# A change to a kernel

A Trainium2 kernel in raw Bass. Each change is traced through the code before it is run; then its result is given, and at the end why.

## The inputs

From the reference program:

~~~python
D_MODEL = 2048
BATCH = 1
SEQ = 512
DEPTH = 1
DEC_BATCH = 8
DEC_SEQ = 1
PAST_LEN = 4096
PAGE_SIZE = 128
EPS = 1e-6
NEG_INF = -1e30
MIX_WIDTH = D_MODEL
A_GROUPS = 4
A_DIM = 128
A_WIDTH = A_GROUPS * A_DIM
CHUNK = 128
B_HEADS = 16
B_KV_HEADS = 2
B_HEAD_DIM = 64
GQA = B_HEADS // B_KV_HEADS
B_WIDTH = B_HEADS * B_HEAD_DIM
B_KV_WIDTH = B_KV_HEADS * B_HEAD_DIM
WINDOW = 128
N_BUCKETS = 32
MAX_DISTANCE = 128
C_HEADS = 4
C_QK_DIM = 64
C_V_DIM = 128
C_QK_WIDTH = C_HEADS * C_QK_DIM
C_WIDTH = C_HEADS * C_V_DIM
MLSTM_CHUNK = 64
IN_SPLITS = (A_WIDTH, A_WIDTH, B_WIDTH, B_KV_WIDTH, B_KV_WIDTH,
             C_QK_WIDTH, C_QK_WIDTH, C_WIDTH, C_WIDTH, C_HEADS, C_HEADS)
IN_WIDTH = sum(IN_SPLITS)
IN_OFFSETS = tuple(int(o) for o in np.cumsum(IN_SPLITS)[:-1])
D_FF = 5632
CONV_W = 3
kernel_name = "hybrid_sgu_swa_mlstm_convffn_step"
~~~

The reference program's inputs, by name, type and shape:

~~~text
x_prompt: float32 [1, 512, 2048]
x_sample: float32 [8, 1, 2048]
cache_swa_k: float32 [1, 8, 128, 2, 64]
cache_swa_v: float32 [1, 8, 128, 2, 64]
state_mlstm_C: float32 [1, 8, 4, 64, 128]
state_mlstm_n: float32 [1, 8, 4, 64]
state_mlstm_m: float32 [1, 8, 4]
state_ffn_conv: float32 [1, 8, 2, 11264]
rel_bias: float32 [32, 16]
norm1: float32 [1, 2048]
w_in: float32 [1, 2048, 3848]
a_v_gain: float32 [1, 512]
a_spatial_w: float32 [1, 4, 128, 128]
a_spatial_b: float32 [1, 4, 128]
b_q_gain: float32 [1, 64]
b_k_gain: float32 [1, 64]
b_sinks: float32 [1, 16]
c_gate_bias: float32 [1, 8]
c_h_gain: float32 [1, 512]
w_out: float32 [1, 2048, 2048]
norm2: float32 [1, 2048]
w_up: float32 [1, 2048, 11264]
ffn_conv_w: float32 [1, 3, 11264]
ffn_conv_b: float32 [1, 11264]
w_down: float32 [1, 5632, 2048]
~~~

## The kernel

This version passes the check below. Parts that the changes do not touch are left out, as marked.

~~~python
from contextlib import ExitStack
import numpy as np
import concourse.bass as bass
from concourse import mybir
F32 = mybir.dt.float32
F32R = mybir.dt.float32r
ACT = mybir.ActivationFunctionType
ALU = mybir.AluOpType
AX_X = mybir.AxisListType.X
P = 128
D = 2048
KC = D // P
T = 512
S = 8
N = T + S
NH = N // 2
NB = T // P
EPS = 1e-6
NEG = -1e30
IN_W = 3848
FF = 5632
F2 = 2 * FF
FC = FF // P
GC = 4
NG = FC // GC
WINDOW = 128
NBUCKET = 32
Z_CQ, Z_CK, Z_CV, Z_AV, Z_BK, Z_BV, Z_BQ, Z_CO, Z_AU, Z_N = 0, 2, 4, 8, 12, 13, 14, 22, 26, 30
COL_C, COL_AV, COL_BK, COL_BQ, COL_AU, COL_G = 2304, 512, 2048, 1024, 0, 3840
SLICE0 = 11
K_ORDER = [4 * c + k for k in range(4) for c in range(4)]
U_OUT = Z_N
U_FFN = U_OUT + KC
U_GRP = 2 * GC
# ... lines 35 to 41 stand in the diff
Q_AT = [sum(PIECES_OF[:m]) for m in range(GC + 1)]
L_AT = [sum(LOWS_OF[:m]) for m in range(GC + 1)]
S_AT = [sum(SEVEN[:m]) for m in range(GC + 1)]
Q_DOWN, L_DOWN = Q_AT[GC], L_AT[GC]
Q_GRP = 4 * U_GRP + Q_DOWN
L_GRP = 4 * U_GRP + L_DOWN
Q_FFN = 4 * U_FFN + 4 * U_GRP - Q_GRP
L_FFN = 4 * U_FFN + 4 * U_GRP - L_GRP
Q_LAST = Q_FFN + (NG - 1) * Q_GRP
L_LAST = L_FFN + (NG - 1) * L_GRP
def bucket_of(dist):
    n = max(dist, 0)
    if n < NBUCKET // 2:
        return n
    large = NBUCKET // 2 + int(np.float32(np.log(np.float32(n) / np.float32(16))) / np.log(8.0) * 16)
    return min(large, NBUCKET - 1)
def bucket_table():
    e = np.zeros((NBUCKET + 1, 384), np.float32)
    for w in range(384):
        dist = 255 - w
        e[bucket_of(dist) if 0 <= dist < WINDOW else NBUCKET, w] = 1.0
    return e
def hybrid_layer(nc, io):
    ctx = ExitStack()
    base = (nc.sbuf_base + 31) // 32 * 32
    limit = nc.sbuf_usable_end // 32 * 32
    class Region:
        def __init__(self, start, size):
            self.start, self.end, self.at = start, start + size, start
        def again(self):
            return Region(self.start, self.end - self.start)
        def take(self, name, shape, dt=F32):
            size = int(np.prod(shape[1:])) * 4
            size = (size + 31) // 32 * 32
            assert self.at + size <= self.end, (name, self.at + size - self.end)
            t = nc.alloc_sbuf_tensor_at(name, shape, dt, offset=self.at)
            self.at += size
            return t
    ACTB = 2 * KC * N * 4
    XB = KC * N * 4
    keep = Region(base, limit - base - 2 * ACTB - XB)
    r_act = Region(keep.end, ACTB)
    r_z = Region(r_act.end, ACTB)
    r_x = Region(r_z.end, XB)
    ident = keep.take("ident", [P, P])
    ones = keep.take("ones", [P, P])
    pairones = keep.take("pairones", [P, P])
    causal = keep.take("causal", [P, P])
    r_rows = Region(keep.at, P * 4)
    vrow = keep.take("vrow", [48, P])
    rowsel = r_rows.take("rowsel", [P, P])
    vecs = keep.take("vecs", [P, 48])
    G1, G2, GAV, GCH, GBQ, GBK = 0, 16, 32, 36, 40, 41
    sel_at = keep.at
    sel = keep.take("sel", [4, 4, P])
    rs1 = keep.take("rs1", [P, N])
    r_rs2 = Region(keep.at, N * 4)
    rs2 = keep.take("rs2", [P, N])
    ws = r_rs2.again().take("ws", [P, 4, P])
    wst = r_rs2.again().take("wst", [P, 4, P])
    small = keep.take("small", [P, 64])
    gbi = keep.take("gbi", [4, 1])
    gbf = keep.take("gbf", [36, 1])
    gain2 = keep.take("gain2", [P, 2])
    raw = keep.take("raw", [P, 2, KC * P])
    whi = keep.take("whi", [P, 4, 4, P], F32R)
    wlo = keep.take("wlo", [P, 4, 4, P], F32R)
    act_hi = r_act.take("act_hi", [P, KC, N], F32R)
    act_lo = r_act.take("act_lo", [P, KC, N], F32R)
    z0 = r_z.again()
    xtok = z0.take("xtok", [P, 5, D])
    xjunk = z0.take("xjunk", [P, D])
    wg_raw = z0.take("wg_raw", [P, KC, S])
    rel33 = z0.take("rel33", [33, 16])
    hot = z0.take("hot", [33, 384])
    brow = z0.take("brow", [16, 384])
    wgs = z0.take("wgs", [P, KC, 32])
    gsel = z0.take("gsel", [P, 36])
    gsum = z0.take("gsum", [P, N])
    z1 = r_z.again()
    zT = z1.take("zT", [P, Z_N, N])
    z2 = r_z.again()
    h2_hi = z2.take("h2_hi", [P, KC, N], F32R)
    h2_lo = z2.take("h2_lo", [P, KC, N], F32R)
    xT = r_x.take("xT", [P, KC, N])
    ctx.enter_context(nc.allow_non_contiguous_dma(reason="small states, a few hundred elements"))
    ps = ctx.enter_context(nc.psum_tensor("ps", [P, 8, 512], F32))
    spill = nc.dram_tensor("x_spill", [P, KC * N], F32, kind="Internal").ap()
    BR = 32
    BIAS_PITCH = (BR + 1) * 384
    bias_rows = nc.dram_tensor("bias_rows", [16, BR + 1, 384], F32, kind="Internal").ap()
    def sem(name):
        return ctx.enter_context(nc.semaphore(name))
    out_done = sem("out_done")
    stores = [0]
    def stored():
        stores[0] += 16
        return 16
    raw_in = [sem("raw_in0"), sem("raw_in1")]
    w_hi = sem("w_hi")
    w_lo = sem("w_lo")
    w_used = sem("w_used")
    z_free = sem("z_free")
    chain_v, chain_a, chain_p = sem("chain_v"), sem("chain_a"), sem("chain_p")
    x_in = [sem(f"x_in{i}") for i in range(5)]
    vec_in, misc_in, wg_in = sem("vec_in"), sem("misc_in"), sem("wg_in")
    const_made = sem("const_made")
    x_tr, x_ev_a, x_ev_v = sem("x_tr"), sem("x_ev_a"), sem("x_ev_v")
    vec_tr, vec_ev, rs_diag, rs_mm, rs_ready = (sem(n) for n in ("vec_tr", "vec_ev", "rs_diag", "rs_mm", "rs_ready"))
    var_v, var_a = sem("var_v"), sem("var_a")
    h_hi, h_lo = sem("h_hi"), sem("h_lo")
    wg_ready, g_part, g_copied, g_mm = (sem(n) for n in ("wg_ready", "g_part", "g_copied", "g_mm"))
    spilled = sem("spilled")
    def qslot(t, k):
        return t[:, k, :, :]
    def rawq(k, s):
        return raw[:, s, :].rearrange("p (c k n) -> p c k n", c=4, k=4)[:, :, k, :]
    def pair(b):
        return ps[:, b:b + 2, 0:NH]
    def halves(ap):
        return ap.rearrange("p (h n) -> p h n", h=2)
    w_in, w_out, w_up, w_down = io["w_in"], io["w_out"], io["w_up"], io["w_down"]
    def cols_of(w, col):
        return w[:, bass.ds(col, P)].rearrange("(c p) n -> p c n", p=P)
    def down_of(row, m):
        return w_down[bass.ds(row, GC * P), 512 * m:512 * m + 512].rearrange("(c p) n -> p c n", p=P)
    def unit_dst(u, down):
        if down:
            return raw[:, u, :].rearrange("p (c n) -> p c n", c=GC)
        return raw[:, u, :].rearrange("p (c n) -> p c n", c=KC)
# ... lines 172 to 178 stand in the diff
        return PRODUCTS[p][0] if SEVEN[m] else (BANK_A, BANK_C)[p % 2]
    def last_use(m, p):
        for q in range(Q_AT[m] + p - 1, -1, -1):
            m2 = max(x for x in range(GC) if Q_AT[x] <= q)
            if down_bank(m2, q - Q_AT[m2]) == down_bank(m, p):
                return q
        return None
    def low_index(p):
        return p if p < P_LOW else p - 1
    def raw_block(slot, r, k):
        return raw[:, slot, :].rearrange("p (s i g r n) -> p s r i g n", s=2, i=2, g=2, r=2)[:, k, r]
    def four(t):
        return t.rearrange("p (i g n) -> p i g n", i=2, g=2)
    def down_weights(p, slot):
        if WEIGHTS[p][0] == "s":
            return four(sums[:, WEIGHTS[p][1], :])
        return raw_block(slot, WEIGHTS[p][1], WEIGHTS[p][2])
    def ring(t, k):
        return t[:, k, :, :].rearrange("p (i g) n -> p i g n", i=2)
    def e_half(t, j):
        return t[:, :, E_SLOT[j], :]
    block = ctx.enter_context(nc.Block())
    r_ssq = Region(keep.at, 2 * N * 4)
    ssq = keep.take("ssq", [P, 2, N])
    rs_end = keep.at
    bbc = r_ssq.again().take("bbc", [P, 4, P])
    v8 = r_ssq.take("v8", [8, 512])
    k8 = r_ssq.take("k8", [8, 256])
    ssum = rs1
    cX = r_x.again()
    gi = cX.take("gi", [4, 8, N])
    cH = Region(gi_start := r_x.start, 6 * N * 4)
    gf = nc.alloc_sbuf_tensor_at("gf", [36, 4, N], F32, offset=gi_start)
    dmat = cH.take("dmat", [P, 1280])
    pmat = cH.take("pmat", [P, 1280])
    tmpm = cH.take("tmpm", [P, T])
    vtok = cX.take("vtok", [P, NB, 4, P + 1])
    kw = cX.take("kw", [P, NB, 4, 64])
    qab = cX.take("qab", [P, T])
    den = cX.take("den", [P, T])
    cout = z1.take("cout", [P, 2, P + 1])
    ct = z1.take("ct", [P, 8, 4])
    cs = z1.take("cs", [P, 2, 16])
    emts = z1.take("emts", [P, 32])
    kws = z1.take("kws", [P, 2, S])
    ns = z1.take("ns", [P, 2 * S])
    nq = z1.take("nq", [P, 2, S])
    hs = z1.take("hs", [P, 3, 32])
    m0 = z1.take("m0", [4, S])
    gs = z1.take("gs", [4, 2, S])
    dsq = z1.take("dsq", [P, 18, S])
    dvar = z1.take("dvar", [P, 18, S])
    w00 = z1.take("w00", [P, 4])
    asmp = z1.take("asmp", [P, 4, S])
    nX = r_x.again()
    nsq = nX.take("nsq", [P, 4, T])
    head_rows = nX.take("head_rows", [P, 2, T])
    cst = nX.take("cst", [P, 2 * S, P])
    nX = Region(r_x.end - 8704, 8704)
    nsqa = Region(nX.at, 8192).take("nsqa", [P, 4, T])
    vnt = Region(nX.at, 8192).take("vnt", [P, NB, 4, P])
    vm = nX.take("vm", [8, 2, S * P])
    def tiles_of_z(first, count):
        return Region(r_z.start + first * N * 4, count * N * 4)
    nsqb = [tiles_of_z(Z_AU + i, 1).take(f"nsqb{i}", [P, T]) for i in range(2)]
    nvar = [tiles_of_z(Z_AU + 2 + i, 1).take(f"nvar{i}", [P, T]) for i in range(2)]
    xg = [tiles_of_z(28 + i, 1).take(f"xg{i}", [P, N]) for i in range(2)]
# ... lines 246 to 360 left out
    def norm_dve(dve, u, link):
# ... lines 362 to 367 left out
        nc.vector.tensor_scalar(var[:], ps[:, 2 * ((u + 1) % 2), :], 1.0 / 64, EPS, ALU.mult, ALU.add)\
# ... lines 369 to 374 left out
    def _(pe):
        def unit_mm(q0, bank, before=None):
# ... lines 377 to 381 left out
        def tile_mm(k, bank, w_h, w_l, x_h=None, x_l=None, ready=None):
# ... lines 383 to 456 left out
        unit_mm(4, 2, before=turn_norm)
# ... lines 458 to 681 left out
        def up_mm(q0, bank, before=None):
# ... lines 683 to 699 left out
        def down_unit(m, q0, l0, low0, ev0, read0, read1):
            for p in range(PIECES_OF[m]):
# ... lines 702 to 709 left out
                for kind, (w, x) in enumerate(((whi, g_hi), (whi, g_lo), (wlo, g_hi))):
                    if kind == 2 and SEVEN[m] and p == P_LOW:
                        pe.wait_ge(s("w_lo_v"), low0 + (S_AT[m] + 1))
                    elif kind == 2:
                        pe.wait_ge(w_lo, l0 + (L_AT[m] + (low_index(p) if SEVEN[m] else p) + 1))
                    for i in range(2):
                        for j in range(2):
                            if SEVEN[m]:
# ... lines 718 to 724 left out
                                                      stop=(kind == 2 and i == 1 and j == 1))
                mm.then_inc(w_used, 1)
        def first_up(k):
            pe.wait_ge(s("h2_lo"), 13 + k)
        def sum_squares():
            pe.wait_ge(s("o_sum"), KC)
            for h in range(2):
                mm = nc.tensor.matmul(ps[:, 4 + h, 0:NH], ones[:], ssum[:, h * NH:(h + 1) * NH], start=True, stop=True)
            mm.then_inc(s("o_sum_mm"), 1)
        def turn_params(grp, d0):
            pe.wait_ge(s("par_in"), grp * 48 + 48)
            if d0 is not None:
                pe.wait_ge(s("d_ev"), d0 + 2)
                begun(pe)
            for c in range(2 * GC):
                t = nc.tensor.transpose(ps[:, 6, 20 * c:20 * c + 20], par_rows[:, c // GC, (c % GC) * P:(c % GC + 1) * P],
                                        ident[0:20, 0:20])
            t.then_inc(s("par_turn"), 1)
        def up_units(q0, use0, j, before=None, params=None):
            for u in range(2):
                pe.wait_ge(z_free, use0 + (2 * j + u + 1))
                up_mm(q0 + 4 * u, 2 * u, before if u == 0 else None)
                if before is not None and u == 0:
                    sum_squares()
                if params is not None and u == (0 if before is None else 1):
                    turn_params(*params)
        up_units(4 * U_FFN, U_FFN, 0, first_up, (0, None))
        for j in range(1, GC):
            up_units(4 * U_FFN + 8 * j, U_FFN, j)
        with pe.Fori(1, NG - 1) as i:
            q0, l0, use0 = i * Q_GRP + Q_FFN, i * L_GRP + L_FFN, i * 8 + U_FFN
            up_units(l0, use0, 0, None, (i, i * Q_DOWN - Q_DOWN))
            pe.wait_ge(s("par_ready"), i + 1)
            pe.wait_ge(s("g_lo"), i * 6)
            begun(pe)
            for m in range(GC):
                down_unit(m, q0 + 8, l0 + 8, i * NS + (GC - NS), i * Q_DOWN + (2 - Q_DOWN), use0 + 3, use0 + 4)
            begun(pe)
            with pe.Fori(1, GC) as jj:
                pe.wait_ge(s("d_ev"), i * Q_DOWN)
                up_units(l0 + jj * 8 + L_DOWN, use0 + jj * 2, 0)
        def turn_tail():
            pe.wait_ge(z_free, U_FFN + 8 * NG + 2)
            pe.wait_ge(s("d_ev"), Q_DOWN * (NG - 2) + Q_AT[2] + 2 - 2)
            for r in range(2 * FC // TT):
                tails = ztail[:, TT * r:TT * r + TT, :].rearrange("p t s -> p (t s)")
                t = nc.tensor.transpose(ps[0:TROWS, r // 4, (r % 4) * P:(r % 4 + 1) * P], tails, ident[:])
            t.then_inc(s("t_turn"), 1)
        def turn_y(dt):
            pe.wait_ge(s("d_add"), dt + 3)
            if dt >= 2:
                pe.wait_ge(s("y_read"), dt - 1)
            for j in range(NB):
                t = nc.tensor.transpose(ps[:, dt % 2, j * P:(j + 1) * P], xT[:, dt, j * P:(j + 1) * P], ident[:])
            t.then_inc(s("y_turn"), 1)
            if dt % 4 == 3:
                q = dt // 4
                if q >= 2:
                    pe.wait_ge(s("y8_read"), q - 1)
                for c in range(4):
                    t = nc.tensor.transpose(ps[0:S, 2 + q % 2, c * P:(c + 1) * P], xT[:, 4 * q + c, T:N], ident[:])
                t.then_inc(s("y8_turn"), 1)
        last = NG - 1
        q0, l0, use0, ev0 = Q_LAST, L_LAST, last * 8 + U_FFN, Q_DOWN * (last - 1) + 2
        up_units(l0, use0, 0, None, (last, Q_DOWN * (last - 1)))
        for j in range(1, GC):
            up_units(l0 + 8 * j, use0, j)
        pe.wait_ge(s("par_ready"), last + 1)
        pe.wait_ge(s("g_lo"), last * 6)
        for m in range(GC):
            if m == GC - 1:
                pe.wait_ge(s("t_read"), 2)
            down_unit(m, q0 + 4 * U_GRP, l0 + 4 * U_GRP, NS * (last - 1) + GC, ev0, use0 + 9, use0 + 10)
            if m == 1:
                turn_tail()
        pe.wait_ge(s("g_lo"), last * 6 + GC)
        pe.wait_ge(s("d_ev"), ev0 + Q_DOWN - 1)
        for m in range(GC):
            for k in down_mm(l0 + 4 * U_GRP + L_DOWN + 4 * m, 4 * m):
                if m == 0 and k == 0:
                    pe.wait_ge(s("d_ev"), ev0 + Q_DOWN)
                if 4 * m + k >= 1:
                    turn_y(4 * m + k - 1)
        turn_y(15)
    @block.scalar
    def _(act):
        link = Chain(act, chain_a)
        def q_hi(q, k, slot, landed):
            if k == 0:
                act.wait_ge(raw_in[slot], landed)
            act.wait_ge(w_used, q + 1)
            nc.scalar.activation(whi[:, k, :, :], rawq(k, slot), ACT.Copy)\
                .then_inc(w_hi, 1)
        def unit_hi(q0, slot, landed):
            for k in range(4):
                q_hi(q0 + k, k, slot, landed)
        for rows, name, a, b in (((0, 16), "norm1", 0, D), ((16, 32), "norm2", 0, D),
                                 ((32, 36), "a_v_gain", 0, 512), ((36, 40), "c_h_gain", 0, 512)):
            act.dma_start(vrow[rows[0]:rows[1], :], io[name].rearrange("l (c p) -> (l c) p", p=P)).then_inc(vec_in, 16)
        for row, name in ((40, "b_q_gain"), (41, "b_k_gain")):
            for h in range(2):
                act.dma_start(vrow[row:row + 1, 64 * h:64 * h + 64], io[name]).then_inc(vec_in, 16)
        act.dma_start(rel33[0:32, :], io["rel_bias"]).then_inc(s("rel_in"), 16)
        act.dma_start(hot[:], io["bucket_table"]).then_inc(s("rel_in"), 16)
        def square(i, n=P):
            nc.scalar.activation(xtok[0:n, i, :], xtok[0:n, i, :], ACT.Square, accum_out=small[0:n, i:i + 1]).then_inc(s("x_sq"), 1)
        for idx in range(0, 16, 2):
            i, c4 = idx // 4, idx % 4
            if idx == 12:
                square(0)
            act.wait_ge(x_tr, idx + 1)
            nc.scalar.activation(xT[:, 4 * c4:4 * c4 + 4, i * P:(i + 1) * P],
                                 ps[:, idx % XB5, :].rearrange("p (c n) -> p c n", c=4), ACT.Copy).then_inc(x_ev_a, 1)
        act.wait_ge(x_ev_a, 8)
        act.wait_ge(x_ev_v, 9)
        act.wait_ge(vec_ev, 1)
        for i, c in enumerate(K_ORDER):
            nc.scalar.activation(act_hi[:, c, :], xT[:, c, :], ACT.Copy, scale=vecs[:, G1 + c:G1 + c + 1]).then_inc(h_hi, 1)
            if i % 4 == 0:
                q_hi(i // 4, i // 4, 0, 16)
            if i in POOL_CHUNKS:
                if i // 4 >= 2:
                    act.wait_ge(s("h_lo_pool"), i // 4 - 1)
                nc.scalar.activation(xg[i // 4 % 2][:], xT[:, c, :], ACT.Copy, scale=vecs[:, G1 + c:G1 + c + 1])\
                    .then_inc(s("x_scaled"), 1)
        def hi_pairs(first, last):
            with act.Fori(first, last) as i:
                unit_hi(i * 8 + 4, 1, i * 16 + 16)
                unit_hi(i * 8 + 8, 0, i * 16 + 32)
        act.wait_ge(s("rel_mm"), 1)
        nc.scalar.activation(brow[:], ps[0:16, 5, P:T], ACT.Copy, scale=8.0).then_inc(s("rel_read"), 1)
        q_hi(4, 0, 1, 16)
        act.wait_ge(g_part, 1)
        nc.scalar.activation(gsum[:, 0:2 * P], ps[:, 6, 0:2 * P], ACT.Copy)
        nc.scalar.activation(gsum[:, 2 * P:N], ps[:, 7, 0:N - 2 * P], ACT.Copy).then_inc(g_copied, 1)
        act.wait_ge(x_in[2], 16)
        square(2)
        q_hi(5, 1, 1, 16)
        act.wait_ge(s("x_sq"), 2)
        square(4, S)
        q_hi(6, 2, 1, 16)
# ... lines 866 to 1079 left out
            nc.scalar.activation(cg[:], zg[:, 2:], ACT.Identity, scale=cpar[:, 0, j, 18:19], bias=cpar[:, 0, j, 19:20])\
                .then_inc(s("f_tg"), 1)
        def start_a(n, j):
            act.wait_ge(s("f_za"), n + 1)
            nc.scalar.activation(ca[:], za[:, 2:], ACT.Identity, scale=cpar[:, 1, j, 18:19], bias=cpar[:, 1, j, 19:20])\
                .then_inc(s("f_ta"), 1)
        def silu(n, j):
            act.wait_ge(s("f_cg"), n + 1)
            nc.scalar.activation(cg[:], cg[:], ACT.Silu).then_inc(s("f_silu"), 1)
        gms = [gm0, gm1, gm2, gm0]
        ems = [gm0, gm1, gm2, gm3]
        def seven_hi(q, p, slot, landed, sums_made):
            if p == 0:
                act.wait_ge(raw_in[slot], landed)
            if p in SUM_MADE:
                act.wait_ge(s("s_made"), sums_made + SUM_MADE[p])
            act.wait_ge(w_used, q + 1)
            nc.scalar.activation(ring(whi, p % 4), down_weights(p, slot), ACT.Copy).then_inc(w_hi, 1)
        def gated_hi(n, j):
            act.wait_ge(s("f_m"), n + 1)
            nc.scalar.activation(g_hi[:, j % 2, 2 * (j // 2):2 * (j // 2) + 2, :], halves(gms[j][:]), ACT.Copy)                .then_inc(s("g_hi"), 1)
        def mixed_hi(n, i):
            act.wait_ge(s("g_mix"), n + 1)
            nc.scalar.activation(g_hi[:, i, 4:8, :], tmix[:], ACT.Copy).then_inc(s("g_hi"), 1)
        def last_hi(n, j):
            act.wait_ge(s("f_m"), n + 1)
            nc.scalar.activation(e_half(g_hi, j), halves(ems[j][:]), ACT.Copy).then_inc(s("g_hi"), 1)
        def ffn_group_act(q0, pair0, grp, with_down, ends=False):
            nonlocal n_group
            n_group = grp
            n0 = grp * GC
            downs = (2, 2 + GC) if with_down else ((U_GRP, U_GRP + GC) if ends else (99, 99))
            units = GC * 3 if with_down else U_GRP
            if ends:
                units = U_GRP + 2 * GC
            due = {} if with_down or ends else {(1, 3): [(norm_root, 0, 0)]}
            if with_down or ends:
                due.setdefault((1, 1), []).append((mixed_hi, grp * 2 - 1, 1))
            for j in range(GC):
                g = 2 * j + (GC if with_down and j else 0)
                n = n0 + j
                if with_down and j == 0:
                    at = (2, 1), (3, 0), (3, 1), (6, 3)
                elif g + 3 <= units:
                    at = (g + 2, 1), (g + 3, 0), (g + 3, 1), (g + 3, 2)
                else:
                    at = (g + 2, 1), (units, 3), (units, 3), (units, 3)
                due.setdefault(at[0], []).append((start_g, n, j))
                due.setdefault(at[1], []).append((start_a, n, j))
                due.setdefault(at[2], []).append((silu, n, j))
                if ends:
                    e_at = ((U_GRP + 3, 4 + j) if j < 3 else (U_GRP + GC, 0))
                    due.setdefault(e_at, []).append((last_hi, n, j))
                else:
                    due.setdefault(at[3], []).append((gated_hi, n, j))
                    if j == 2:
                        due.setdefault((g + 3, 3), []).append((mixed_hi, grp * 2, 0))
            at_piece = 4
            back = 0
            for u in range(1, units + (0 if ends else 1)):
                m = u - downs[0] if downs[0] <= u < downs[1] else None
                seven = m is not None and SEVEN[m]
                landed = pair0 + 16 * (u // 2)
                for k in range(PIECES if seven else 4):
                    far = back if k < 3 else 0
                    if seven:
                        seven_hi(q0 + (at_piece + far), k, u % 2, landed, grp * (4 * NS) + 4 * (S_AT[m] - NS))
                    else:
                        q_hi(q0 + (at_piece + far), k, u % 2, landed)
                    at_piece += 1
                    if ends and (u, k) == (U_GRP + 3, 0):
                        read_tail()
                    for step, n, j in due.get((u, k), []):
                        if step is gated_hi and j == 0 and with_down:
                            act.wait_ge(w_used, q0 + (8 + Q_DOWN + 4))
                        step(n, j)
                back = 1 if seven else 0
        n_group = 0
        ffn_group_act(4 * U_FFN, 8 * U_FFN + 16 + RAW_MORE, 0, False)
        with act.Fori(1, NG - 1) as i:
            ffn_group_act(i * Q_GRP + Q_FFN, i * 96 + (8 * (U_FFN + U_GRP - 12 + 2) + RAW_MORE), i, True)
        def read_tail():
            for h in range(2):
                act.wait_ge(s("t_turn"), 1)
                nc.scalar.activation(trow[:, 4 * h:4 * h + 4, :].rearrange("p r n -> p (r n)"), ps[0:TROWS, h, :],
                                     ACT.Copy).then_inc(s("t_read"), 1)
        ffn_group_act(Q_LAST, 8 * U_LAST + 16 + RAW_MORE, NG - 1, False, True)
        for q in range(4):
            act.wait_ge(s("y8_turn"), q + 1)
            nc.scalar.activation(ytok8[:, 512 * q:512 * q + 512], ps[0:S, 2 + q % 2, :], ACT.Copy).then_inc(s("y8_read"), 1)
    def read_y(dve, dt):
        dve.wait_ge(s("y_turn"), dt + 1)
        nc.vector.tensor_copy(ytok[:, :, dt * P:(dt + 1) * P], ps[:, dt % 2, :].rearrange("p (j n) -> p j n", j=NB))\
            .then_inc(s("y_read"), 1)
    @block.vector
    def _(dve):
        link = Chain(dve, chain_v)
        mult, add, sub, mx = ALU.mult, ALU.add, ALU.subtract, ALU.max
        tt, stt, ts = nc.vector.tensor_tensor, nc.vector.scalar_tensor_tensor, nc.vector.tensor_scalar
        dve.nop().then_inc(z_free, 2)
        dve.nop().then_inc(w_used, 4)
        link(nc.vector.memset(wgs[:], 0.0))
        nc.vector.memset(rel33[32:33, :], NEG).then_inc(s("rel_set"), 1)
        link(nc.vector.memset(small[:], 1.0))
        def square(i):
            link(nc.vector.tensor_tensor_reduce(out=xtok[:, i, :], in0=xtok[:, i, :], in1=xtok[:, i, :], scale=1.0,
                                                scalar=0.0, op0=mult, op1=add, accum_out=small[:, i:i + 1]))
        for idx in range(1, 16, 2):
            i, c4 = idx // 4, idx % 4
            dve.wait_ge(x_tr, idx + 1)
            nc.vector.tensor_copy(xT[:, 4 * c4:4 * c4 + 4, i * P:(i + 1) * P],
                                  ps[:, idx % XB5, :].rearrange("p (c n) -> p c n", c=4)).then_inc(x_ev_v, 1)
            if idx == 7:
                dve.wait_ge(vec_tr, 1)
                nc.vector.tensor_copy(vecs[:, 0:42], ps[:, 7, 0:42]).then_inc(vec_ev, 1)
                dve.wait_ge(vec_ev, 1)
            if idx == 11:
                dve.wait_ge(x_in[1], 16)
                square(1)
        dve.wait_ge(x_tr, 17)
        nc.vector.tensor_copy(xT[:, :, T:N], ps[:, 5, 0:P].rearrange("p (c n) -> p c n", c=KC)).then_inc(x_ev_v, 1)
        dve.wait_ge(wg_in, 16)
        tt(wgs[:, :, 0:S], wg_raw[:], vecs[:, G1:G1 + KC].rearrange("p (c a) -> p c a", a=1).broadcast_to([P, KC, S]), mult)\
            .then_inc(wg_ready, 1)
        dve.wait_ge(x_ev_v, 9)
        dve.wait_ge(x_ev_a, 8)
        for i, c in enumerate(K_ORDER):
            if i in POOL_CHUNKS:
                continue
            dve.wait_ge(h_hi, i + 1)
            stt(out=act_lo[:, c, :], in0=xT[:, c, :], scalar=vecs[:, G1 + c:G1 + c + 1], in1=act_hi[:, c, :].bitcast(F32),
                op0=mult, op1=sub).then_inc(h_lo, 1)
        dve.wait_ge(x_in[3], 16)
        square(3)
        dve.wait_ge(s("x_sq"), 3)
        nc.vector.tensor_scalar(small[:, 8:13], small[:, 0:5], 1.0 / D, EPS, mult, add).then_inc(var_v, 1)
        dve.wait_ge(var_a, 1)
        link(nc.vector.reciprocal(small[:, 24:29], small[:, 16:21]))
        dve.wait_ge(const_made, 1)
        for i in range(NB):
            ts(xjunk[:, i * P:(i + 1) * P], ident[:], small[:, 24 + i:25 + i], None, mult)
        ts(xjunk[0:S, 512:512 + S], ident[0:S, 0:S], small[0:S, 28:29], None, mult).then_inc(rs_diag, 1)
# ... lines 1222 to 1240 left out
        link(ts(gf[rf, 0, :], gf[rf, 0, :], gbf[rf, :], None, add))
        stt(out=gf[rf, 1, :], in0=gf[rf, 0, :], scalar=-1.0, in1=gf[rf, 0, :], op0=mult, op1=mx).then_inc(s("c_fabs"), 1)
        link(ts(gi[:, 0, :], gi[:, 0, :], gbi[:], None, add))
# ... lines 1244 to 1246 left out
        link(tt(gf[rf, 3, :], gf[rf, 3, :], gf[rf, 2, :], sub))
        link(nc.vector.memset(gf[rf, 0, :], 1.0))
        link(nc.vector.tensor_tensor_scan(gf[rf, 1, 0:T], gf[rf, 0, 0:T], gf[rf, 3, 0:T], 0.0, mult, add))
        link(nc.vector.tensor_copy(gf[rf, 1, T:N], gf[rf, 3, T:N]))
        link(nc.vector.tensor_copy(gi[:, 1, :], gf[rf, 1, :]))
        link(tt(gi[:, 2, :], gi[:, 0, :], gi[:, 1, :], sub))
        link(nc.vector.tensor_tensor_scan(gi[:, 3, 0:T], gi[:, 2, 0:T], gi[:, 2, 0:T], 0.0, mx, mx))
        link(tt(gi[:, 3, T:N], gi[:, 2, T:N], m0[:], mx))
        link(tt(gi[:, 4, :], gi[:, 1, :], gi[:, 3, :], add))
        link(tt(gs[:, 0, :], gi[:, 2, T:N], gi[:, 3, T:N], sub))
        link(tt(gs[:, 1, :], m0[:], gi[:, 3, T:N], sub))
# ... lines 1258 to 1263 left out
        def keys(t2):
# ... lines 1265 to 1272 left out
            if t2 == 1:
# ... lines 1274 to 1277 left out
                link(tt(n_kb, n_kb, kws[:], add))
                link(tt(nq[:], zT[:, Z_CQ:Z_CQ + 2, T:N], n_kb, mult))
            dve.wait_ge(s("c_v_read"), (2, 5)[t2])
        def scores(h):
            if h == 0:
                dve.wait_ge(out_done, 32)
            tt(tmpm[:].rearrange("p (j n) -> p j n", j=NB), ps[:, 4, :].rearrange("p (j n) -> p j n", j=NB),
               causal[:].rearrange("p (j n) -> p j n", j=1).broadcast_to([P, NB, P]), add).then_inc(s("c_masked"), 1)
# ... lines 1286 to 1299 left out
        def late(g):
            if g == 21:
                for b in (4, 5):
                    o = ts(head_rows[:, b - 4, :], ps[:, b, :], 1.0 / P, EPS, mult, add)
# ... lines 1304 to 1312 left out
            if g in (24, 25):
                for half in range(2):
                    c_v = cst[:].rearrange("p (b k) e -> p k b e", k=2)[:, g - 24, 4 * half:4 * half + 4, :]
                    link(tt(c_v, c_v, ps[:, 4 + half, :].rearrange("p (b e) -> p b e", b=4), add))
# ... lines 1317 to 1343 left out
            if g == 27:
                ts(dvar[:, 0:8, :], ps[:, 7, 0:8 * S].rearrange("p (c b) -> p c b", b=S), 1.0 / P, EPS, mult, add)
                ts(dvar[:, 8:18, :], ps[:, 7, 8 * S:18 * S].rearrange("p (c b) -> p c b", b=S), 1.0 / 64, EPS, mult, add)\
# ... lines 1347 to 1355 left out
            if g == 28:
                dve.wait_ge(s("a_in"), 32)
                for c in range(4):
                    o = ts(asmp[:, c, :], zT[:, Z_AV + c, T:N], w00[:, c:c + 1], bbc[:, c, 0:1], mult, add)
            if g == 29:
                dve.wait_ge(s("a_gelu"), 2)
                tt(zT[:, Z_AU:Z_AU + 4, T:N], zT[:, Z_AU:Z_AU + 4, T:N], asmp[:], mult)
                for c in range(4):
                    link(tt(amix[:].rearrange("p (j n) -> p j n", j=NB), ps[:, 4 + c, :].rearrange("p (j n) -> p j n", j=NB),
                            bbc[:, c:c + 1, :].broadcast_to([P, NB, P]), add))
# ... lines 1366 to 1378 left out
        def mix_lo(tile, c, name):
            tt(ax[:, 1, c, :], zT[:, tile, :], ax[:, 0, c, :].bitcast(F32), sub).then_inc(s(name), 1)
# ... lines 1381 to 1407 left out
        def sample(m):
            if m == 4:
                link(ts(s_s[:, P:P + 1], bsink[:], -1.0, None, mult))
                dve.wait_ge(s("b_s8t"), 1)
                nc.vector.tensor_tensor_reduce(out=s_s[:, 0:P], in0=ps[:, 7, 0:P], in1=bias_s[:], scale=-0.125,
                                               scalar=s_s[:, P:P + 1], op0=add, op1=ALU.min, accum_out=mx8[:, 0:1])                    .then_inc(s("b_max8"), 1)
# ... lines 1414 to 1425 left out
        def score(n):
# ... lines 1427 to 1433 left out
            for r in range(2):
                o = nc.vector.tensor_tensor_reduce(
                    out=sx[:, b, r, lo:256], in0=ps[:, 4 + r, lo:256], in1=bst[:, u % 2, r, lo:256], scale=-0.125,
                    scalar=sinkbc[:, 2 * u + r:2 * u + r + 1], op0=add, op1=ALU.min, accum_out=mxn[:, b, r, 0:1])
# ... lines 1438 to 1449 left out
        def add_half(d):
# ... lines 1451 to 1457 left out
            tt(x, pair(2 * (tile % 2)), x, add).then_inc(s("o_half"), 1)
        def late_lo(u):
            dve.wait_ge(s("b_hi"), u + 1)
            tt(bx[:, 1, u, :], zT[:, Z_BQ + u, :], bx[:, 0, u, :].bitcast(F32), sub).then_inc(s("b_lo"), 1)
        for m in range(ROUNDS + 1):
# ... lines 1463 to 1468 left out
                scale(m - AHEAD - 1)
            if m >= AHEAD + 9 and (m - AHEAD - 9) % 4 == 0:
                late_lo((m - AHEAD - 9) // 4)
            d = dense_in.get(m - 1)
            if d is not None and d % 4 >= 2 and d < 2 * KC:
                add_half(d)
        link(nc.vector.memset(ssum[:], 0.0))
        def one(ap):
            return ap.rearrange("p a n -> p (a n)")
        def residual(i, u):
            n = i * 2 + u
            tile = bass.ds(n, 1)
            begun(dve)
            nc.vector.tensor_copy(gain2[:, u:u + 1], vecs[:, bass.ds(n + G2, 1)])
            dve.wait_ge(w_used, i * 4 + (4 * U_LATE + 7 + u))
            x2 = xT[:, tile, :].rearrange("p a (h n) -> p (a h) n", h=2)
            tt(x2, pair(2 * u), x2, add).then_inc(z_free, 1)
            dve.wait_ge(z_free, n + (Z_N + 3))
            dve.wait_ge(s("o_sq"), n + 1)
            tt(ssum[:], ssum[:], ssq[:, u, :], add).then_inc(s("o_sum"), 1)
            dve.wait_ge(s("h2_hi"), n + 1)
            stt(out=one(h2_lo[:, tile, :]), in0=one(xT[:, tile, :]), scalar=gain2[:, u:u + 1],
                in1=one(h2_hi[:, tile, :]).bitcast(F32), op0=mult, op1=sub).then_inc(s("h2_lo"), 1)
            dve.wait_ge(s("h2_lo"), n + 1)
        dve.wait_ge(out_done, 16 * EARLY_STORES)
        with dve.Fori(0, KC // 2) as i:
            for u in range(2):
                residual(i, u)
        dve.wait_ge(w_used, USED_OUT)
        link(nc.vector.memset(zg[:, 0:2], 0.0))
        link(nc.vector.memset(za[:, 0:2], 0.0))
        dve.wait_ge(s("o_sum_mm"), 1)
        ts(halves(rs2[:]), pair(4), 1.0 / D, EPS, mult, add).then_inc(s("o_mean"), 1)
        dve.nop().then_inc(s("d_add"), 2)
        dve.wait_ge(s("o_root"), 1)
        link(nc.vector.reciprocal(rs2[:], rs2[:]))
        gms = [gm0, gm1, gm2, gm0]
        ems = [gm0, gm1, gm2, gm3]
        def down_tiles(m, r, h):
            return xT[:, 4 * m:4 * m + 4, :].rearrange("p (g r) (h n) -> p g r h n", r=2, h=2)[:, :, r, h, :]
        def take_product(q0, ev0, m, p):
            dve.wait_ge(w_used, q0 + (Q_AT[m] + p + 5))
            if SEVEN[m] and p not in (0, 2):
                dve.wait_ge(s("d_ev"), ev0 + (Q_AT[m] + p))
            src = pair(down_bank(m, p))
            acc = qacc[:, 2 * m:2 * m + 2, :]
            if not SEVEN[m]:
                x2 = halves(xT[:, 4 * m + p, :])
                ins = tt(x2, src, x2, add)
            elif p == 0:
                tt(acc, src, acc, add)
                ins = tt(down_tiles(m, 0, 0), src, down_tiles(m, 0, 0), add)
            elif p == 1:
                ins = tt(acc, src, acc, add)
            elif p == 2:
                tt(down_tiles(m, 0, 1), src, down_tiles(m, 0, 1), add)
                ins = tt(down_tiles(m, 1, 1), src, down_tiles(m, 1, 1), add)
            elif p == 3:
                tt(down_tiles(m, 1, 0), src, down_tiles(m, 1, 0), add)
                ins = tt(down_tiles(m, 1, 1), src, down_tiles(m, 1, 1), add)
            else:
                x2 = down_tiles(m, *((0, 0), (0, 1), (1, 0))[p - 4])
                ins = tt(x2, src, x2, add)
            ins.then_inc(s("d_ev"), 1)
        def weight_sum(made, m, i, landed):
            if i == 0:
                dve.wait_ge(raw_in[m % 2], landed)
            else:
# ... lines 1537 to 1543 stand in the diff
            tt(ring(wlo, P_LOW % 4), down_weights(P_LOW, m % 2), ring(whi, P_LOW % 4).bitcast(F32), sub)                .then_inc(s("w_lo_v"), 1)
        def after_product(q0, ev0, made, raw0, m, p):
            take_product(q0, ev0, m, p)
            if SEVEN[m] and p == 1:
# ... lines 1548 to 1555 stand in the diff
            n0 = grp * GC
            made = grp * (4 * NS) - 4 * NS
            ev0 = grp * Q_DOWN + (2 - Q_DOWN)
            raw0 = pair0 + 16 * (U_GRP // 2 if ends else 1)
            qd = q0 + (4 * U_GRP if ends else 8)
            def then(ins):
                told[0] += 1
                ins.then_inc(s("f_steps"), 1)
                dve.wait_ge(s("f_steps"), base + told[0])
            def read(n, half, off, j):
                z, name, bank = ((zg, "f_zg", 0), (za, "f_za", 2))[half]
                dve.wait_ge(w_used, q0 + (off + 8))
                tt(halves(z[:, 2:]), pair(bank), halves(rs2[:]), mult).then_inc(s(name), 1)
                dve.wait_ge(s(name), n + 1)
                begun(dve)
                nc.vector.tensor_copy(ztail[:, bass.ds(tail(half, j), 1), :].rearrange("p a n -> p (a n)"), z[:, T:])\
                    .then_inc(z_free, 1)
            def conv(n, half, j):
                z, c_, name = ((zg, cg, "f_tg"), (za, ca, "f_ta"))[half]
                par = cpar[:, half, j, :]
                dve.wait_ge(s(name), n + 1)
                old = par[:, 0:16].rearrange("p (b t) -> p t b", t=2)
                for tap, from_col in ((1, 1), (0, 0)):
                    stt(out=c_[:, T:N], in0=old[:, tap, :], scalar=par[:, 16 + tap:17 + tap], in1=c_[:, T:N],
                        op0=mult, op1=add)
                    ins = stt(out=c_[:, 0:T], in0=z[:, from_col:from_col + T], scalar=par[:, 16 + tap:17 + tap],
                              in1=c_[:, 0:T], op0=mult, op1=add)
                    if tap:
                        then(ins)
                if half:
                    then(ins)
                else:
                    ins.then_inc(s("f_cg"), 1)
            def gate(n, j):
                dve.wait_ge(s("f_silu"), n + 1)
                tt((ems if ends else gms)[j][:], cg[:], ca[:], mult).then_inc(s("f_m"), 1)
                dve.wait_ge(s("f_m"), n + 1)
            def lo(n, j):
                dve.wait_ge(s("g_hi"), grp * 6 + (j + 1 + (j == 3)))
                to = slice(2 * (j // 2), 2 * (j // 2) + 2)
                tt(g_lo[:, j % 2, to, :], halves(gms[j][:]), g_hi[:, j % 2, to, :].bitcast(F32), sub).then_inc(s("g_lo"), 1)
            def mix(i):
                g0, g1 = gms[i], gms[i + 2]
                a, b, c, d = (slice(0, NH), slice(NH, N), slice(0, NH), slice(NH, N))
                then(tt(tmix[:, 0, :], g0[:, b], g0[:, a], sub))
                then(tt(tmix[:, 1, :], g1[:, d], tmix[:, 0, :], sub))
                tt(tmix[:, 2, :], g1[:, d], g0[:, b], sub)
                tt(tmix[:, 3, :], g1[:, c], tmix[:, 1, :], sub).then_inc(s("g_mix"), 1)
            def mixed_lo(i, before):
                dve.wait_ge(s("g_hi"), grp * 6 + (0 if before else 4))
                tt(g_lo[:, i, 4:8, :], tmix[:], g_hi[:, i, 4:8, :].bitcast(F32), sub).then_inc(s("g_lo"), 1)
            def last_lo(j):
                dve.wait_ge(s("g_hi"), grp * 6 + (j + 1))
                tt(e_half(g_lo, j), halves(ems[j][:]), e_half(g_hi, j).bitcast(F32), sub).then_inc(s("g_lo"), 1)
            if with_down or ends:
                mixed_lo(1, True)
            for j in range(GC):
                g = 2 * j + (GC if with_down and j else 0)
                off = 8 * j + (Q_DOWN if with_down and j else 0)
                n = n0 + j
                downs = (with_down and j == 0) or (ends and j == GC - 1)
                read(n, 0, off, j)
                read(n, 1, off + 4, j)
                if downs:
                    conv(n, 0, j)
                    for m in range(GC):
                        for p in range(PIECES_OF[m]):
# ... lines 1623 to 1627 left out
                            if ends and m == GC - 1 and p >= 3:
# ... lines 1629 to 1633 left out
                if not ends:
# ... lines 1635 to 1644 left out
        with dve.Fori(1, NG - 1) as i:
            steps = ffn_group_dve(i * Q_GRP + Q_FFN, i * 96 + (8 * (U_FFN + U_GRP - 12 + 2) + RAW_MORE), i, i * steps0,
# ... lines 1647 to 1650 left out
        for e in range(16):
            m = e // 4
            if e % 4 == 0 and SEVEN[m]:
                for r, h in ((0, 1), (1, 0), (1, 1)):
                    ins = tt(down_tiles(m, r, h), down_tiles(m, r, h), qacc[:, 2 * m:2 * m + 2, :], add)
                link(ins)
            dve.wait_ge(w_used, Q_LAST + 4 * U_GRP + Q_DOWN + e + 5)
            x2 = halves(xT[:, e, :])
            tt(x2, pair(4 + 2 * (e % 2)), x2, add).then_inc(s("d_add"), 1)
# ... lines 1660 to 1663 left out
    def _(pool):
# ... lines 1665 to 1671 left out
        for rows in range(2):
            cols = ident[:].rearrange("p (q m) -> p q m", q=4)[:, :, 4 * rows:4 * rows + 4]
            to = gsel[:, 32 * rows:32 * rows + 4]
            link(nc.gpsimd.tensor_tensor(to, cols[:, 0], cols[:, 1], ALU.add))
            for q in (2, 3):
                link(nc.gpsimd.tensor_tensor(to, to, cols[:, q], ALU.add))
# ... lines 1678 to 1723 left out
        split_pairs(Z_N // 2 + 1, (U_FFN + U_GRP) // 2)
# ... lines 1725 to 1729 left out
        def down_split(q, m):
            for p in range(PIECES_OF[m]):
                if SEVEN[m] and p == P_LOW:
# ... lines 1733 to 1735 left out
                src = down_weights(p, m % 2) if SEVEN[m] else rawq(k, m % 2)
                to, high = (ring(wlo, k), ring(whi, k)) if SEVEN[m] else (wlo[:, k, :, :], whi[:, k, :, :])
                nc.gpsimd.tensor_tensor(to, src, high.bitcast(F32), ALU.subtract).then_inc(w_lo, 1)
        with pool.Fori(1, NG - 1) as i:
# ... lines 1740 to 1744 left out
            for u in range(2, U_GRP):
                up_split(q0 + (Q_DOWN + 4 * u), u)
        for u in range(U_GRP):
            up_split(Q_LAST + 4 * u, u)
        for m in range(GC):
            down_split(Q_LAST + 4 * U_GRP, m)
        for u in range(GC):
            up_split(Q_LAST + 4 * U_GRP + Q_DOWN + 4 * u, u)
    @block.sync
    def _(sp):
# ... lines 1755 to 1847 left out
        def load_group(grp, col, split, with_down):
            def up(j):
                return [cols_of(w_up, col + j * P), cols_of(w_up, col + (FF + j * P))]
            def load_after(unit, slot, low, two_back, down=False):
                sp.wait_ge(w_lo, low)
                if two_back is not None and SEVEN[two_back]:
# ... lines 1854 to 1930 left out
~~~

## The check

Each version is built for the chip and then run in the instruction-level simulator with its race detector on. The run must end, and the outputs must be finite and agree with the reference within bounds. A version can fail by a data race, a semaphore race, a deadlock, NaN or inf, wrong values, a read of memory that it has not written, or a refusal by the build. The simulator fills memory that was never written with NaN and refuses most reads of bytes that still belong to an earlier tile.

## Change 1, to the kernel above

~~~diff
--- before.py
+++ after.py
@@ -35,7 +35,7 @@
 U_ALL = U_FFN + NG * (U_GRP + GC)
 U_LAST = U_ALL - U_GRP - 2 * GC
 PIECES = 7
-SEVEN = (False, True, False, True)
+SEVEN = (False, True, True, True)
 NS = sum(SEVEN)
 PIECES_OF = [PIECES if x else 4 for x in SEVEN]
 LOWS_OF = [PIECES - 1 if x else 4 for x in SEVEN]
@@ -172,7 +172,7 @@
     BANK_A, BANK_B, BANK_C, BANK_D = 4, 0, 6, 2
     PRODUCTS = [(BANK_B, 0), (BANK_D, 5), (BANK_A, 4), (BANK_C, 6), (BANK_B, 2), (BANK_A, 3), (BANK_C, 7)]
     WEIGHTS = [("a", 0, 0), ("s", 1), ("s", 0), ("s", 2), ("a", 0, 1), ("s", 1), ("a", 1, 1)]
-    SUM_MADE = {1: 2, 2: 2, 3: 3, 5: 4}
+    SUM_MADE = {1: 3, 2: 1, 3: 2, 5: 4}
     P_LOW = 5
     E_SLOT = [0, 5, 4, 6]
     def down_bank(m, p):
@@ -1537,7 +1537,7 @@
                 dve.wait_ge(s("s_made"), made + (4 * S_AT[m] + i))
             a11, a12, a21, a22 = (raw_block(m % 2, r, k) for r in range(2) for k in range(2))
             s1, s2, s3 = (four(sums[:, x, :]) for x in range(3))
-            to, x, y, op = ((s1, a21, a22, add), (s2, s1, a11, sub), (s3, a11, a21, sub), (s2, a12, s2, sub))[i]
+            to, x, y, op = ((s1, a21, a22, add), (s3, a11, a21, sub), (s2, s1, a11, sub), (s2, a12, s2, sub))[i]
             tt(to, x, y, op).then_inc(s("s_made"), 1)
         def weight_low(q0, m):
             dve.wait_ge(w_hi, q0 + (Q_AT[m] + P_LOW + 1))
@@ -1548,8 +1548,8 @@
                 weight_sum(made, m, 3, None)
             if SEVEN[m] and p == 2:
                 weight_low(q0, m)
-            if m + 1 < GC and SEVEN[m + 1] and p == PIECES_OF[m] - 4:
-                for i in range(3):
+            if m + 1 < GC and SEVEN[m + 1]:
+                for i in ({3: (0,), 4: (1,), 5: (2,)} if SEVEN[m] else {0: (0, 1, 2)}).get(p, ()):
                     weight_sum(made, m + 1, i, raw0 + 16 * ((m + 1) // 2))
         def ffn_group_dve(q0, pair0, grp, base, tail, with_down, ends=False):
             told = [0]
~~~

### Trace

1. Hunks in order.
   - `SEVEN` gains m=2. This moves `NS`, `PIECES_OF`, `LOWS_OF`, `Q_AT`, `L_AT`, `S_AT`, every wait built on them, and the PSUM banks of unit 2.
   - `SUM_MADE` becomes {1:3, 2:1, 3:2, 5:4}, used in ACT waits on `s_made`.
   - `weight_sum` makes its sums in the order s1, s3, s2, then the second s2 (slots 0, 2, 1, 1 of `sums`).
   - `after_product` spreads the next unit's three sums over p=3, 4, 5 when the current unit is seven, else all at p=0.

2. Counts. `PIECES_OF`=[4,7,7,7], so `Q_AT`=[0,4,11,18,25]. `LOWS_OF`=[4,6,6,6], so `L_DOWN`=22. `S_AT`=[0,0,1,2,3], `NS`=3. DVE's `made` at grp=1 is 12-12=0; ACT's base `grp * (4 * NS) + 4 * (S_AT[m] - NS)` gives 0, 4, 8 for m=1, 2, 3. They agree. PE's `w_lo_v` base is 4 at i=1, and in the last group 3*(last-1)+4, the same form.

3. Do the new `SUM_MADE` values match the order? p1 reads slot 1 (s2), third made: 3. p2 reads slot 0, first: 1. p3 reads slot 2, second: 2. p5 reads the remade slot 1: 4. s2 uses s1 and waits for `s_made` to reach i=2, past s1. All match.

4. Can unit 2's sums overwrite unit 1's too early? Slot 0 is written after `take_product` of (1,3), whose `w_used` wait means product 3 is finished, so both splits of p2 are over. Slot 2 follows product 4, and p3 was its reader. Slot 1 follows product 5, whose hi and `weight_low` reads came before. Safe.

5. Raw slot for m=2: slot 0, DVE wait `raw0 + 16 * (2 // 2)` = pair0+32. ACT at u=4 uses pair0+16*2, the same. The refill's extra wait sits in left-out lines.

6. Does a seven after a seven upset the ring of four? Hi of (2,0) reuses slot 0, last used by (1,4). With far=1 and local piece 11, the wait `w_used` ≥ q+1, counting the initial 4, covers pieces through 8, which is (1,4). (2,1) and (2,2) cover 9 and 10. k=3 needs only piece 7. Good.

7. Is there a cycle? DVE after (1,5) makes s2 for unit 2; ACT hi (2,1) needs it; PE reaches (1,5) without that hi. At (2,2), `weight_low` needs hi p5, which needs sum 4, made after (2,1). No cycle shows.

8. `qacc[:, 2*m:2*m+2, :]` now reaches 4:6 for m=2. Unit 3 already reaches 6:8, so the extent is enough. Its initialisation is left out.

9. PSUM banks. Unit 2 formerly alternated banks 4 and 6; now it uses 0,2,4,6,0,4,6, each a pair. Who else uses 0 and 1 meanwhile? In the last group `if m == 1: turn_tail()` transposes the tails into `ps[0:TROWS, r // 4, ...]`, and the readout is `ps[0:TROWS, h, :]` for h=0,1. The wait protecting the readout is `if m == GC - 1: pe.wait_ge(s("t_read"), 2)`, before unit 3 only.

10. When does ACT read? At `(u, k) == (U_GRP + 3, 0)`, after hi (3,0). That hi is local piece 18 with far=1, so it waits for pieces through 15 = 11+4, product (2,4). Products (2,0) and (2,4) both go to `pair(0)`, columns 0:260 of banks 0 and 1. Both are therefore finished before `read_tail` copies into `trow`.

11. Could a left-out PE wait save (2,0) by waiting for `t_read`? That readout itself waits for product (2,4), so such a wait would deadlock; no printed line adds one. Hence the tails in columns 0:260 of both banks are replaced by product values, and `trow` receives finite matmul results in place of convolution tails.

12. Is it also a race? PE's transpose and overwrite run in order on one engine. ACT's read follows product (2,4) through `w_used`, and (3,0) waits for `t_read`. DVE's read of (2,4) may overlap ACT's read of banks 0 and 1 with nothing between them. The Trainium skill's PSUM page counts even two reads of one bank and quadrant as a collision, so a conflict report is possible, depending on timing and on whether the checker counts reads.

13. Ranking: the lost tails are certain on every schedule; the read-read collision is only possible. The sums, ring and counts hold. The forecast is a run that ends with wrong convolution-state values from `trow`, with a bank conflict as the lesser alternative.

Verdict before the run: it gives wrong values (chance of passing: 4 in 100).

### Result

The version failed with a data race.

~~~text
PsumBankConflict: PSUM bank conflict (core 0): DVE READ(ps) and the earlier Activation READ(ps) both use PSUM bank 0, partitions 0-31, and nothing orders them: the earlier instruction is Activation instruction #1267 and engine DVE is only synchronized with Activation instructions through #1264.
Prior Instruction I-9707 : ACT Activation wait:S[t_turn]>=1 out=[dt.float32@trow_163_set:[[1024, 110], [1, 512]]] in=[dt.float32@ps_set:[[4096, 110], [1, 512]], 0, 1, 0] func=ActivationFunctionType.Copy  update:S[t_read]++1
Current Instruction I-11650 : DVE TensorTensor wait:S[d_ev]>=242 out=[dt.float32@xT_82_set+4160:[[8320, 128], [1040, 2], [1, 260]]] in=[dt.float32@ps_set:[[4096, 128], [512, 2], [1, 260]], dt.float32@xT_82_set+4160:[[8320, 128], [1040, 2], [1, 260]]] op=AluOpType.add  update:S[d_ev]++1
~~~

## Trying a fix

Steps 9 to 12 found it. DVE's wait `d_ev` 242 is `ev0` 227 + 11 + 4, product (2,4), reading `pair(0)`; Activation #1267 is `read_tail` reading bank 0. Ordering those reads would still leave overwritten tails: (2,0) must wait for `t_read`, and `read_tail` must precede hi (2,4), which needs (2,0).

~~~diff
--- before.py
+++ after.py
@@ -793,5 +793,5 @@
         pe.wait_ge(s("g_lo"), last * 6)
         for m in range(GC):
-            if m == GC - 1:
+            if m == 2:
                 pe.wait_ge(s("t_read"), 2)
             down_unit(m, q0 + 4 * U_GRP, l0 + 4 * U_GRP, NS * (last - 1) + GC, ev0, use0 + 9, use0 + 10)
@@ -1148,5 +1148,5 @@
                         q_hi(q0 + (at_piece + far), k, u % 2, landed)
                     at_piece += 1
-                    if ends and (u, k) == (U_GRP + 3, 0):
+                    if ends and (u, k) == (U_GRP + 2, 3):
                         read_tail()
                     for step, n, j in due.get((u, k), []):
~~~

Hi (2,0) to (2,3) need products only through (1,6), and their sums are made after (1,3) to (1,5), so ACT reaches `read_tail` without unit 2. PE then passes `t_read`, overwrites banks 0 and 1, and DVE's reads follow through `w_used`. No cycle shows. The remaining risks are storage shared by `trow`, whose placement is left out, now written earlier, and a later fault in the left-out refill or `qacc` lines that the stopped run never reached. Chance of passing: 84 in 100.

The patched version passed the check.

The run confirms that both moved lines build, end and agree with the reference; it was not run on a chip. The patch cures the fault: the tails are copied before product (2,0) overwrites them, and DVE's unit 2 reads follow. It keeps all of the change and gives up any overlap of unit 2's products with the readout. The feared `trow`, refill and `qacc` faults did not show. Neither moved line was tested alone.

## Why change 1 failed

The deciding rule, from the Trainium skill's PSUM page and the message, is that two engines' accesses to one bank and quadrant must be ordered, reads included. Before the change unit 2 alternated banks 4 and 6, so the `t_read` wait before unit 3 was enough. That page has colliding reads return wrong data on trn2, and the tails are overwritten as well, so a chip is harmed.

The trace in hindsight. Step 12 named the pair that the message reports, but called it "possible, depending on timing and on whether the checker counts reads". Step 13 then ranked it below the lost tails.

The check states a race detector and the result says "nothing orders them": what counts is a missing order, not an overlap in time. Step 12 had already written that nothing stands between the two reads, and it cited the page that counts read against read. A detector fault stops the run at the instruction, while wrong tails show only when outputs are compared at the end.

Steps 9 to 11 hold: banks 0,2,4,6,0,4,6, pieces through 15, and columns 0:260 of both banks overwritten. The failing run stopped before any output was compared, so the wrong values were never seen. The patched version does not have that second fault, because PE waits for `t_read` before unit 2. The recounts in steps 2 to 7 also agree with the printed code.

To carry over. When a table change moves a unit's products to other PSUM banks, list every side user of those banks and check that its readout is ordered before the new writes and against the other engine's reads. An unordered pair of reads of one PSUM bank and quadrant by two engines is met during the run, before any output is compared.
